# A change to a kernel

A Trainium2 kernel in raw Bass. Each change is traced through the code before it is run; then its result is given, and at the end why.

## The inputs

From the reference program:

~~~python
D_MODEL = 1024
BATCH = 1
SEQ = 512
DEPTH = 2
BLOCK = 128
EPS = 1e-6
HEAD_DIM = 64
SB_HEADS = 8
SW_HEADS = 8
SW_KV_HEADS = 2
SW_GROUP = SW_HEADS // SW_KV_HEADS
WINDOW = 128
SB_WIDTH = SB_HEADS * HEAD_DIM
SW_Q_WIDTH = SW_HEADS * HEAD_DIM
SW_KV_WIDTH = SW_KV_HEADS * HEAD_DIM
EVEN_SPLITS = [SB_WIDTH, SB_WIDTH, SB_WIDTH, SW_Q_WIDTH, SW_KV_WIDTH, SW_KV_WIDTH]
EVEN_IN_WIDTH = sum(EVEN_SPLITS)
EVEN_OUT_WIDTH = SB_WIDTH + SW_Q_WIDTH
REL_BUCKETS = 32
REL_MAX_DIST = 128
MLA_HEADS = 16
MLA_NOPE_DIM = 64
MLA_ROPE_DIM = 32
MLA_V_DIM = 64
MLA_Q_RANK = 384
MLA_KV_RANK = 256
MLA_DOWN_WIDTH = MLA_Q_RANK + MLA_KV_RANK + MLA_ROPE_DIM
ROPE_THETA = 10000.0
FFN_HIDDEN = -(-8 * D_MODEL // (3 * 256)) * 256
N_EVEN = (DEPTH + 1) // 2
N_ODD = DEPTH // 2
F32 = jnp.float32
DEPTH_2 = 1
MIX_DIM = D_MODEL
RWKV_HEADS = 8
RWKV_HEAD_DIM = 64
RWKV_DIM = RWKV_HEADS * RWKV_HEAD_DIM
LORA_W = 64
LORA_A = 64
LORA_G = 128
DIFF_HEADS = 4
DIFF_HEAD_DIM = 64
Q_BLOCK = 128
def setup_inputs(seed=0):
    out = dict(first_inputs(seed))
    for name, value in second_inputs(seed + 1).items():
        if name != "x":
            out[name + "_2"] = value
    return out
def setup_inputs(seed=0):
    import zlib
    import numpy as np
    out = dict(_drawn_inputs(seed))
    spreads = {}
    factors = {'even_sinks': 2.958,
     'mla_q_norm': 8.0,
     'mla_kv_norm': 7.014,
     'k_k_2': 8.0,
     'ln_x_b_2': 5.959,
     'lambda_q1_2': 4.301,
     'lambda_k1_2': 4.157,
     'lambda_q2_2': 5.789,
     'conv_b_2': 3.486}
    for name, (base, spread) in spreads.items():
        noise = np.random.default_rng([zlib.crc32(name.encode()), seed]).standard_normal(out[name].shape)
        drawn = base * np.exp(spread * noise) if base else spread * noise
        out[name] = __import__('jax').numpy.asarray(drawn.astype(out[name].dtype))
    for name, factor in factors.items():
        out[name] = (out[name] * factor).astype(out[name].dtype)
    return out
~~~

## The kernel

This version passes the check below. Parts that the changes do not touch are left out, as marked.

~~~python
from contextlib import ExitStack
import math
import numpy as np
import concourse.bass as bass
from concourse import mybir
F32 = mybir.dt.float32
F32R = mybir.dt.float32r
I32 = mybir.dt.int32
ACT = mybir.ActivationFunctionType
ALU = mybir.AluOpType
AX = mybir.AxisListType
P = 128
SEQ = 512
D = 1024
KT = D // P
ST = SEQ // P
# ... lines 17 to 25 left out
LAM_INIT = 0.8 - 0.6
LEVELS = 7
UW = 2048
CONST_COLS = {}
def constants():
    q = np.arange(P)[:, None]
    k = np.arange(P)[None, :]
    cols = []
    def put(name, a):
        full = np.zeros((P, a.shape[1]), np.float32)
        full[: a.shape[0]] = a
        at = sum(c.shape[1] for c in cols)
# ... lines 38 to 45 stand in the diff
    put("neg_suffix", np.where(q >= k, -1, 0).astype(np.float32))
    put("neg_ones", -np.ones((P, P), np.float32))
    strict = (q < k).astype(np.float32)
    incl = (q <= k).astype(np.float32)
    put("pair_masks", np.concatenate([strict, incl, strict, incl], 1))
    for level in range(LEVELS):
        b = 1 << level
        m = (q // (2 * b) == k // (2 * b)) & (q % (2 * b) < b) & (k % (2 * b) >= b)
        put(f"level{level}", -m.astype(np.float32))
    m = np.arange(384)
    rel = 255 - m
    ok = (rel >= 0) & (rel < 128)
    relf = np.maximum(rel, 1).astype(np.float32)
    large = 16 + (np.log(relf / np.float32(16)) / np.float32(math.log(8.0)) * np.float32(16)).astype(np.int32)
    large = np.minimum(large, 31)
    bucket = np.where(np.maximum(rel, 0) < 16, np.maximum(rel, 0), large)
    onehot = np.zeros((33, 384), np.float32)
# ... lines 63 to 67 left out
    put("buckets", onehot)
    freq = (np.float32(10000.0) ** (-np.arange(16, dtype=np.float32) / np.float32(16))).astype(np.float32)
    rot = np.zeros((P, 4), np.float32)
# ... lines 71 to 142 left out
def build(nc, d, out, scratch, stages):
    units, first = units_of(stages, d)
    NU = len(units)
    norm_use, sq_base, split_base, n_sq, n_split = {}, {}, {}, 0, 0
# ... lines 147 to 160 left out
    with ExitStack() as ctx:
        def sb(name, shape, dt=F32):
            return ctx.enter_context(nc.sbuf_tensor(name, shape, dt))
        def sem(name):
            return ctx.enter_context(nc.semaphore(name))
        bank = [ctx.enter_context(nc.psum_tensor(f"bank{i}", [P, 512], F32)) for i in range(8)]
        nconst = d["const_cols"].shape[1]
        con = sb("con", [P, nconst])
        X = sb("X", [P, KT, SEQ])
        XH = sb("XH", [P, KT, SEQ], F32R)
        XL = sb("XL", [P, KT, SEQ], F32R)
# ... lines 172 to 175 left out
        masks = sb("masks", [P, 2, P], F32R)
        vec = sb("vec", [P, 3 * P])
# ... lines 178 to 180 left out
        def C(name):
            at, n = CONST_COLS[name]
            return con[:, at:at + n]
        ident = C("ident")
# ... lines 185 to 196 left out
        vcol, vat = {}, 0
        for name, n in VECTORS:
            vcol[name] = vat
            vat += n
        def V(name, i):
            return vec[:, vcol[name] + i:vcol[name] + i + 1]
        w_loaded = [sem("w_loaded0"), sem("w_loaded1")]
        w_hi_ready = sem("w_hi_ready")
        w_lo_ready = sem("w_lo_ready")
        w_used = sem("w_used")
        setup_loaded = sem("setup_loaded")
        x_loaded = sem("x_loaded")
        consts_loaded = sem("consts_loaded")
        side_loaded = sem("side_loaded")
        turned = sem("turned")
        turned_out = sem("turned_out")
        setup_ready = sem("setup_ready")
        bias_row = sem("bias_row")
        bias_row_ready = sem("bias_row_ready")
        bias_out = sem("bias_out")
        bias_back = sem("bias_back")
        bias_turned = sem("bias_turned")
# ... lines 219 to 232 left out
        gains_ready = sem("gains_ready")
        kv_normed = sem("kv_normed")
        norm_hi = sem("norm_hi")
        norm_lo = sem("norm_lo")
# ... lines 237 to 241 left out
        lin_ready = sem("lin_ready")
# ... lines 243 to 340 left out
        xtok = region(4096, ST, D)
# ... lines 342 to 414 left out
        mu1 = small[:, 56:70]
        ka1 = small[:, 70:74]
# ... lines 417 to 420 left out
        tabx = small[0:33, 48:56]
        epsb = small[:, 154:158]
        subg = small[:, 158:159]
        eps2 = small[:, 159:160]
        gain12 = small[:, 160:168]
        gain1c = small[:, 168:176]
# ... lines 427 to 429 left out
        brow = Sb[:, 0, :]
# ... lines 431 to 434 left out
        def V3(i, c, tap, half):
            at = c0 + 44 * tap + 22 * half + c
            return vec[:, bass.ds(i * 2 + at, 1)]
        def VB(i, c, half):
            at = vcol["conv_b_2"] + 22 * half + c
            return vec[:, bass.ds(i * 2 + at, 1)]
        OT_TILES = {"even": 4, "mla": 8, "mix2": 4}
        OT_AT = {"even": 4, "mla": 0, "mix2": 4}
# ... lines 443 to 491 left out
        def wv(u, n, kt):
            return [w[:, u % 2, 0:kt * n].rearrange("p (t n) -> p t n", n=n) for w in (w_hi, w_lo)]
# ... lines 494 to 499 left out
            return {"even": (turned_out, 1 + p + 1), "ffn0": (lin_free, out_tiles("even") + p + 1),
                    "mla": (down_added, down_base["ffn0"] + p + 1), "ffn1": (lin_free, out_tiles("mla") + p + 1),
                    "pre": (down_added, down_base["ffn1"] + p + 1), "post": (lin_free, out_tiles("mix2") + p + 1),
                    "fpre": (normed_out, p + 1), "fpost": (down_ready, down_base["ffn2"] + p + 1)}[name]
# ... lines 504 to 528 left out
        def half_blocks(x, level, odd):
            b = 1 << level
            return x.rearrange("p (n e b) -> p n e b", e=2, b=b)[:, :, odd, :]
        GN = ((4, 5, 6), (0, 1, 7))
        SBOFF = {0: 0, 1: 512, 3: 896, 2: 1024}
        SBANK = {0: (0, 0), 1: (1, 0), 3: (1, 384), 2: (2, 0)}
# ... lines 535 to 543 stand in the diff
                sp.dma_start(dst, src).then_inc(w_loaded[slot], 16)
            def load_plain(u):
                if u >= 2:
# ... lines 547 to 554 stand in the diff
                    gate, up, _ = ffn_weights(stage[:4])
                    load_plain(u)
                    load_plain(u + 1)
                    with sp.Fori(1, HT // 2) as i:
                        for c, w in enumerate((gate, up)):
                            sp.wait_ge(w_lo_ready, i * 2 + (u + c - 1))
                            load((u + c) % 2, w[:, bass.ds(i * 256, 256)].rearrange("(t p) n -> p t n", p=P))
                    u += HT
                elif stage.startswith("ffn"):
                    down = ffn_weights(stage[:4])[2]
                    load_plain(u)
                    load_plain(u + 1)
                    with sp.Fori(1, 5) as i:
                        for c in range(2):
                            sp.wait_ge(w_lo_ready, i * 2 + (u + c - 1))
                            src = down[bass.ds(i * (4 * P) + c * 2 * P, 2 * P), :]
                            load((u + c) % 2, src.rearrange("(t p) n -> p t n", p=P))
                    load_plain(u + 10)
                    u += HT // 2
                else:
                    load_plain(u)
                    u += 1
            for k in range(KT):
                sp.wait_ge(turned_out, 9 + k + 1)
                sp.dma_start(out[0].rearrange("(a p) n -> p a n", p=P)[:, :, P * k:P * (k + 1)],
                             xtok[:, :, P * k:P * (k + 1)]).then_inc(stored, 16)
            sp.wait_ge(stored, 16 * KT)
        @block.gpsimd
        def _(pool):
# ... lines 584 to 588 left out
            def sum_squares(name):
                for k in range(sq_count(name) - (name == "post")):
# ... lines 591 to 597 left out
                    else:
                        pool.wait_ge(sq_used, summed(j))
                        pool.tensor_tensor(acc, acc, squares[:, j % 3, :], ALU.add).then_inc(sq_used, 1)
            pool.dma_start(sinks, d["even_sinks"].broadcast_to([P, 8])).then_inc(side_loaded, 16)
            pool.dma_start(tabx[0:32, :], d["rel_bias_table"]).then_inc(side_loaded, 16)
            pool.dma_start(posb.bitcast(I32), d["positions"].broadcast_to([P, SEQ])).then_inc(pos_loaded, 16)
            sum_squares("even")
            pool.wait_ge(bias_row_ready, 1)
            pool.dma_start(scratch, brow[0:8, 0:384]).then_inc(bias_out, 16)
# ... lines 607 to 610 left out
            for s in stages:
# ... lines 612 to 618 left out
                if s == "mla":
# ... lines 620 to 622 left out
                    for half in range(2):
                        for h in range(8):
# ... lines 625 to 627 left out
                            pool.tensor_tensor(qc[64:96, h, :], qc[64:96, h, :], rtmp[64:96, h % 2, :],
                                               ALU.add).then_inc(rope_done, 1)
                if s == "mix2":
# ... lines 631 to 640 left out
                    for n in range(NCH):
                        for level in range(1, LEVELS):
                            for g in range(2):
                                at = (n * (LEVELS - 1) + level - 1) * 2 + g
                                if level == 1 and g == 0:
                                    pool.wait_ge(rw_am, 8 * n + 8)
                                if at >= 2:
                                    pool.wait_ge(rw_t, at - 1)
# ... lines 649 to 652 left out
        def _(act):
# ... lines 654 to 680 left out
            def high(name, p):
                k = tile_at(name, p)
                act.wait_ge(*x_ready(name, p))
                act.activation(XH[:, k, :], X[:, k, :], ACT.Copy, scale=gain_of(name, k)).then_inc(norm_hi, 1)
# ... lines 685 to 701 left out
            def attention(name):
                A = ATT[name]
                groups, g0, h0 = A["list"], A["g0"], A["h0"]
                def evacuate(n):
                    g = g0 + n
                    h, gi, tiles = groups[n]
                    lo, hi = tiles[0][3], tiles[-1][3] + P * tiles[-1][2]
# ... lines 709 to 711 left out
                    act.activation(PTb[:, g % 2, lo:hi], bank[3 + g % 2][:, lo:hi], ACT.Copy).then_inc(at_pt, 1)
# ... lines 713 to 731 left out
            def stick_breaking():
# ... lines 733 to 741 left out
                def weights(h):
                    act.wait_ge(sb_sum, h + 1)
                    for b, (lo, n) in enumerate(((0, 512), (512, 512), (1024, 256))):
                        last = act.activation(SBL[:, h % 3, lo:lo + n], bank[3 * (h % 2) + b][:, 0:n], ACT.Exp)
# ... lines 746 to 755 left out
            def out_pair(t):
# ... lines 757 to 759 left out
                act.activation(XH[:, t, :], bank[6 + t % 2][:, :], ACT.Copy).then_inc(sb_ohi, 1)
            def residual(stage, name):
                for u in tok_units(stage):
                    split(u + 1)
                    for t in range(2):
                        mean_square(name, 2 * (u - first[stage]) + t)
                for k in range(KT):
                    if k < KT - 1:
# ... lines 768 to 779 stand in the diff
                reciprocal_root("even")
# ... lines 781 to 786 stand in the diff
            def ffn_hidden_split(s, u0, j):
                for c in range(2):
                    k = 2 * j + c
                    act.activation(XH[:, k % 4, :], hid[:, k, :], ACT.Copy).then_inc(hs_hi, 1)
            def ffn(s):
                u0, h0 = first[s + "_up"], hid_base[s]
# ... lines 793 to 853 left out
                if s == "ffn2":
# ... lines 855 to 857 left out
                    for k in range(KT):
                        act.wait_ge(turned, 9 + k + 1)
                        act.activation(xtok[:, :, P * k:P * (k + 1)], bank[k][:, :].rearrange("p (a n) -> p a n", n=P),
                                       ACT.Copy).then_inc(turned_out, 1)
            def mla():
# ... lines 863 to 874 left out
                for k, at in ((2, 4), (0, 5), (1, 6)):
                    act.wait_ge(lin_free, L + at)
                    square(sq_base["q"] + (1, 2, 0)[k], cq[:, k, :], 384.0 ** -0.5)
                    if at == 5:
                        for i in range(2):
                            act.wait_ge(kv_normed, i + 1)
                            act.wait_ge(xh_free, xh_freed["mla"] + 3 + i + 1)
                            act.activation(XH[:, 3 + i, :], cq[:, 3 + i, :], ACT.Copy).then_inc(norm_hi, 1)
                for k in range(3):
                    act.activation(XH[:, k, :], cq[:, k, :], ACT.Copy, scale=gain_of("q", k)).then_inc(norm_hi, 1)
                L = lin_base["mla"] + 6
                for half in range(2):
# ... lines 887 to 890 left out
                    for u in tok_units(f"mla_kv{half}"):
                        split(u + 1)
                        for t in range(4):
                            act.wait_ge(lin_ready, L + t + 1)
# ... lines 895 to 898 left out
                    for u in tok_units(f"mla_q{half}"):
                        split(u + 1)
                        for t in range(4):
                            h = 4 * (u - first[f"mla_q{half}"]) + t
                            act.wait_ge(lin_ready, L + h + 1)
# ... lines 904 to 908 left out
            def mix2():
                act.wait_ge(gains_ready, 1)
# ... lines 911 to 929 left out
                for u in tok_units("rwkv_in"):
                    split(u + 1)
                    for t in range(2):
                        j = 2 * (u - first["rwkv_in"]) + t
                        act.wait_ge(lin_free, L + j + 1)
                        act.activation(rwkv_tile(j), shift[:, j % 3, :], ACT.Identity,
                                       scale=mu1[:, j:j + 1]).then_inc(lin_act, 1)
# ... lines 937 to 941 left out
                for t in range(4):
                    act.wait_ge(rw_pre, 2 * t + 1)
                    act.activation(sgw[:, t, :], bank[2 + (2 * t) % 4][:, :], ACT.Sigmoid,
                                   bias=V("w_decay0_2", t)).then_inc(rw_sig, 1)
                    act.wait_ge(rw_pre, 2 * t + 2)
                    act.activation(aa[:, t, :], bank[2 + (2 * t + 1) % 4][:, :], ACT.Sigmoid,
                                   bias=V("w_iclr0_2", t)).then_inc(rw_sig, 1)
# ... lines 949 to 963 left out
                for n in range(NCH):
# ... lines 965 to 972 left out
                    for level in range(1, LEVELS):
                        for g in range(2):
                            at = (n * (LEVELS - 1) + level - 1) * 2 + g
                            act.wait_ge(rw_t, at + 1)
                            if at >= 2:
                                act.wait_ge(rw_xx, at - 1)
# ... lines 979 to 992 left out
                for t in range(4):
# ... lines 994 to 996 left out
                    act.activation(XH[:, t, :], Xi[:, t % 2, :], ACT.Copy).then_inc(gn_hi, 1)
                for u in tok_units("mix_out"):
                    split(u + 1)
                    for t in range(2):
                        mean_square("post", 2 * (u - first["mix_out"]) + t)
                reciprocal_root("post")
# ... lines 1003 to 1009 stand in the diff
        def _(dve):
            links = [0]
            def link(ins):
                links[0] += 1
                ins.then_inc(dve_link, 1)
                dve.wait_ge(dve_link, links[0])
            def split(u):
# ... lines 1017 to 1019 left out
                for (to, frm), (hi, _) in zip(split_pieces(u, w_raw, w_lo), split_pieces(u, w_raw, w_hi)):
                    last = dve.tensor_tensor(to, frm, hi.bitcast(F32), ALU.subtract)
                last.then_inc(w_lo_ready, 1)
            def low(name, p):
                k = tile_at(name, p)
                dve.wait_ge(norm_hi, split_base[name] + p + 1)
                dve.scalar_tensor_tensor(XL[:, k, :], X[:, k, :], gain_of(name, k), XH[:, k, :].bitcast(F32),
                                         ALU.mult, ALU.subtract).then_inc(norm_lo, 1)
# ... lines 1028 to 1030 left out
            def head_pairs_out(s, gain):
                for t in range(OT_TILES[s]):
                    dve.wait_ge(ot_hi, ot_base[s] + t + 1)
                    dst = XL[:, OT_AT[s] + t, :]
                    hi = XH[:, OT_AT[s] + t, :].bitcast(F32)
                    dve.scalar_tensor_tensor(dst, bank[t % 2][:, :], 1.0 if gain is None else gain, hi,
                                             ALU.mult, ALU.subtract).then_inc(ot_lo, 1)
            def attention(name):
# ... lines 1039 to 1101 left out
                for n, (h, gi, tiles) in enumerate(groups):
# ... lines 1103 to 1106 left out
            def stick_breaking():
                def softplus(h):
                    dve.wait_ge(sb_ln, h + 1)
                    for b, (lo, n) in enumerate(((0, 512), (512, 512), (1024, 256))):
                        last = dve.scalar_tensor_tensor(SBL[:, h % 3, lo:lo + n], bank[3 * (h % 2) + b][:, 0:n], 0.0,
                                                        SBL[:, h % 3, lo:lo + n], ALU.max, ALU.add)
                    last.then_inc(sb_sp, 1)
                def out_pair(t):
                    dve.wait_ge(sb_ohi, t + 1)
                    dve.tensor_tensor(XL[:, t, :], bank[6 + t % 2][:, :], XH[:, t, :].bitcast(F32),
# ... lines 1117 to 1120 left out
                    if h % 2 == 0 and h >= 4:
                        out_pair(h // 2 - 2)
                out_pair(2)
                out_pair(3)
            def even():
# ... lines 1126 to 1150 stand in the diff
                    j = u - first["even_qkv"]
                    if j == 0:
                        dve.wait_ge(rstd_ready, norm_use["even"] + 1)
                    if j == 4:
                        columns(1)
                    for t in range(2 if j < 4 else 4):
                        dve.wait_ge(lin_ready, L + 1)
                        b = bank[L % 4]
                        if j < 2:
                            dve.scalar_tensor_tensor(qTa[:, 2 * j + t, :], b[:, :], 0.125, rstd, ALU.mult, ALU.mult)\
                                .then_inc(lin_free, 1)
                        elif j < 4:
                            dve.tensor_tensor(kTa[:, 2 * (j - 2) + t, :], b[:, :], rstd, ALU.mult).then_inc(lin_free, 1)
                        else:
# ... lines 1165 to 1170 stand in the diff
                for t in range(4):
                    dve.wait_ge(lin_ready, L + 1)
                    dve.tensor_tensor(qTb[:, t, :], bank[L % 4][:, :], rstd, ALU.mult).then_inc(lin_free, 1)
                    L += 1
                split(qb[1] + 2)
                dve.wait_ge(lin_ready, L + 1)
                dve.tensor_tensor(kTb, bank[L % 4][:, :], rstd, ALU.mult).then_inc(lin_free, 1)
                L += 1
                for t in range(4):
                    dve.wait_ge(lin_ready, L + 1)
                    dve.tensor_scalar(vb[:, t, :], bank[L % 4][:, 0:P], rcol[:, t:t + 1], None, ALU.mult).then_inc(lin_free, 1)
                    L += 1
                for j in range(4):
                    dve.wait_ge(bias_turned, j + 2)
# ... lines 1185 to 1188 left out
                head_pairs_out("even", None)
                residual("even_out", L, "ffn0")
            def residual(stage, L, name):
                for u in tok_units(stage):
                    split(u + 1)
                    for t in range(2):
                        n = 2 * (u - first[stage]) + t
                        dve.wait_ge(lin_ready, L + n + 1)
                        dve.tensor_tensor(X[:, n, :], X[:, n, :], bank[(L + n) % 4][:, :], ALU.add).then_inc(lin_free, 1)
# ... lines 1198 to 1207 left out
            def ffn(s):
# ... lines 1209 to 1262 left out
                with dve.Fori(0, 4) as i:
                    for c in range(2):
# ... lines 1265 to 1268 left out
                        for e in range(2):
                            j = 2 * c + e
                            dve.wait_ge(hs_hi, i * 4 + (hs0 + j + 1))
                            dve.tensor_tensor(XL[:, j:j + 1, :], hid[:, bass.ds(i * 4 + (4 + j), 1), :],
                                              XH[:, j:j + 1, :].bitcast(F32), ALU.subtract).then_inc(hs_lo, 1)
# ... lines 1274 to 1285 left out
                if name == "pre":
                    dve.wait_ge(gains_ready, 1)
                for p in range(KT):
                    n = DOWN_ORDER[s][p]
                    dve.wait_ge(down_ready, down_base[s] + p + 1)
                    dve.tensor_tensor(X[:, n, :], X[:, n, :], bank[p][:, :], ALU.add).then_inc(down_added, 1)
# ... lines 1292 to 1294 left out
            def add_normed():
                dve.wait_ge(rstd_ready, norm_use["post"] + 1)
                dve.wait_ge(first_normed, KT)
                for k in range(KT):
# ... lines 1299 to 1301 left out
                    dve.tensor_tensor(X[:, k, :], X[:, k, :], Y2[:, k, :], ALU.add).then_inc(normed_out, 1)
# ... lines 1303 to 1305 left out
            def last_norm():
# ... lines 1307 to 1309 left out
                for k in range(KT):
# ... lines 1311 to 1314 left out
                    else:
                        dve.wait_ge(sq_used, summed(j0 + k))
                        dve.tensor_tensor(sq_acc, sq_acc, squares[:, (j0 + k) % 3, :], ALU.add).then_inc(sq_used, 1)
                dve.wait_ge(rstd_ready, norm_use["fpost"] + 1)
                dve.wait_ge(f_kept, 1)
                for k in range(KT):
# ... lines 1321 to 1324 left out
                    dve.tensor_tensor(X[:, k, :], X[:, k, :], Y2[:, k, :], ALU.add).then_inc(normed_out, 1)
            def taps(i, c, half, t):
                dve.wait_ge(cv_act, i * 4 + (t + 1))
                dve.scalar_tensor_tensor(cv[:, t, 1:SEQ], raw_u[:, t, 0:SEQ - 1], V3(i, c, 1, half), cv[:, t, 1:SEQ],
                                         ALU.mult, ALU.add).then_inc(cv_one, 1)
                dve.wait_ge(cv_one, i * 4 + (t + 1))
                dve.scalar_tensor_tensor(cv[:, t, 2:SEQ], raw_u[:, t, 0:SEQ - 2], V3(i, c, 0, half), cv[:, t, 2:SEQ],
                                         ALU.mult, ALU.add).then_inc(cv_done, 1)
            def lambda_sums():
# ... lines 1334 to 1337 left out
                dve.tensor_reduce(lam[:, 0:2], odt[:, 0:2, 0:64], AX.X, ALU.add).then_inc(lam_prod, 1)
            def rope_table():
                rot = C("rotary")
                freq, phase, turn, sign = (rot[64:128, j:j + 1] for j in range(4))
# ... lines 1342 to 1355 left out
            def mla():
                L = lin_base["mla"]
                for u in tok_units("mla_down"):
# ... lines 1359 to 1362 left out
                    for t in range(2):
                        dve.wait_ge(lin_ready, L + 1)
# ... lines 1365 to 1368 left out
                        else:
                            dve.wait_ge(rope_ready, 1)
                            turn = rtmp[64:128, 1, :]
# ... lines 1372 to 1376 left out
                            dve.tensor_tensor(krope[64:96, :], krope[64:96, :], rtmp[64:96, 0, :],
                                              ALU.add).then_inc(krope_ready, 1)
# ... lines 1379 to 1384 left out
                for n in range(5):
                    k = (3, 4, 0, 1, 2)[n]
                    dve.wait_ge(norm_hi, split_base["kv"] + n + 1)
                    hi = XH[:, k, :].bitcast(F32)
# ... lines 1389 to 1440 left out
                            dve.scalar_tensor_tensor(X[:, k, :], X[:, k, :], V("final_norm", k), rstd1,
                                                     ALU.mult, ALU.mult).then_inc(first_normed, 1)
# ... lines 1443 to 1490 left out
                dve.scalar_tensor_tensor(to[:, 1:SEQ], shift[:, j % 3, 0:SEQ - 1], V("mu_shift_2", j),
                                         to[:, 1:SEQ], ALU.mult, ALU.add).then_inc(shift_in, 1)
# ... lines 1493 to 1499 left out
                    link(dve.tensor_scalar(RT[:, 3, :], a, V("k_a_2", t), ka1[:, t:t + 1], ALU.mult, ALU.add))
# ... lines 1501 to 1503 left out
                        last = dve.tensor_tensor_scan(RT[:, 4, chunk(n)], C("ones"), sgw[:, t, chunk(n)], 0.0,
                                                      ALU.mult, ALU.add)
# ... lines 1506 to 1529 left out
            def rwkv_chunks():
                for n in range(NCH):
# ... lines 1532 to 1541 left out
                    for level in range(1, LEVELS):
                        for g in range(2):
                            at = (n * (LEVELS - 1) + level - 1) * 2 + g
# ... lines 1545 to 1553 left out
                    dve.tensor_tensor(y, y, bank[2][:, :].rearrange("p (t c) -> p t c", c=CH), ALU.add).then_inc(rw_yc, 1)
# ... lines 1555 to 1591 left out
            dve.wait_ge(setup_loaded, 32)
            dve.tensor_copy(identR[:, :], ident).then_inc(setup_ready, 1)
            dve.wait_ge(turned, 1)
            dve.tensor_copy(vec[:, :], bank[0][:, 0:3 * P]).then_inc(turned_out, 1)
            dve.wait_ge(turned_out, 1)
# ... lines 1597 to 1599 left out
        def _(pe):
            def mean_squares(name):
                if norm_use[name]:
                    pe.wait_ge(rstd_ready, norm_use[name])
                pe.wait_ge(sq_used, all_summed(name))
                pe.matmul(bank[7][:, :], C("ones"), sq_acc, start=True, stop=True).then_inc(ss_ready, 1)
# ... lines 1606 to 1610 left out
            def feature_tile(u, kt, n, cols, M, x0, L, first_k=True, last_k=True, release=False):
                hi, lo = wv(u, n, kt)
# ... lines 1613 to 1619 left out
            def feature_pair(u, n, cols, L, name):
                hi, lo = wv(u, n, KT)
                for p in range(KT):
                    k = tile_at(name, p)
                    pe.wait_ge(norm_lo, split_base[name] + p + 1)
                    for t in range(2):
                        for j, (w, x) in enumerate(((hi, XH), (hi, XL), (lo, XH))):
                            m = pe.matmul(bank[(L + t) % 4][:, :], cols[t](w, k), x[:, k, :],
                                          start=(p == 0 and j == 0), stop=(p == KT - 1 and j == 2))
                        if p == KT - 1:
                            m.then_inc(lin_ready, 1)
            def token_tile(u, kt, n, cols, N, x0, s, L):
                hi, lo = wv(u, n, kt)
# ... lines 1633 to 1642 left out
            def whole(c0):
                return lambda w, k: w[:, k, c0:c0 + P]
            def linear(stage, L, release=False):
                for u in tok_units(stage):
                    unit(u)
                    for t in range(2):
# ... lines 1649 to 1651 left out
                        m.then_inc(lin_ready, 1)
# ... lines 1653 to 1655 left out
            def tick(u, at=6):
                pe.matmul(bank[at][:, 0:2], identR[:, :], identR[:, 0:2], start=True, stop=True).then_inc(w_used, 1)
# ... lines 1658 to 1666 left out
            def attention(name):
# ... lines 1668 to 1682 left out
                def turn(n):
                    g = g0 + n
                    h, gi, tiles = groups[n]
                    pe.wait_ge(at_p, g + 1)
                    if g >= 2:
                        pe.wait_ge(at_pt, g - 1)
                    for i, k0, nk, c in tiles:
                        for j in range(nk):
                            s = slice(c + P * j, c + P * (j + 1))
                            m = pe.transpose(bank[3 + g % 2][:, s], Pb[:, g % 3, s], ident)
                    m.then_inc(at_t, 1)
# ... lines 1694 to 1716 left out
            def stick_breaking():
# ... lines 1718 to 1730 left out
                def suffix(h):
                    pe.wait_ge(sb_sp, h + 1)
                    for j in (0, 1, 3, 2):
                        bk, c = SBANK[j]
                        o = bank[3 * (h % 2) + bk]
                        for e in range(j, 4):
                            m = pe.matmul(o[:, c + P * (e - j):c + SEQ - P * j], C("neg_suffix" if e == j else "neg_ones"),
# ... lines 1738 to 1752 left out
                    suffix(h)
                    if h >= 1:
                        values(h - 1)
                    if h + 2 < 8:
                        z(h + 2)
# ... lines 1758 to 1768 stand in the diff
                        if j < 4:
                            m = feature_tile(u, KT, 256, whole(P * t), P, 0, L)
                        else:
                            m = token_tile(u, KT, 256, lambda w, k: w[:, k, :], 256, 0, t, L)
                        m.then_inc(lin_ready, 1)
# ... lines 1774 to 1785 stand in the diff
                    unit(u)
                    for t in range(4):
                        if part == 0:
                            free(L + t)
                        m = feature_tile(u, 4, 512, whole(P * t), P, 4 * part, L + t, first_k=(part == 0), last_k=(part == 1))
                        if part == 1:
                            m.then_inc(lin_ready, 1)
# ... lines 1793 to 1797 left out
                feature_tile(u, KT, 256, whole(0), P, 0, L).then_inc(lin_ready, 1)
                L += 1
                for t in range(4):
                    free(L)
                    token_tile(u, KT, 256, whole(P), P, 0, t, L).then_inc(lin_ready, 1)
# ... lines 1803 to 1806 left out
                for j in range(4):
                    pe.matmul(bank[3 + j][:, :], C("flip"), winrev[:, 2 * j:2 * j + 2, :], start=True, stop=True)\
                      .then_inc(bias_turned, 1)
# ... lines 1810 to 1815 left out
            def ffn(s):
                name = s if s != "ffn2" else "fpre"
                u0, h0 = first[s + "_up"], hid_base[s]
                def first_pair():
                    pe.wait_ge(w_lo_ready, u0 + 1)
                    hi, lo = wv(u0, 256, KT)
                    for k in range(KT):
                        pe.wait_ge(norm_lo, split_base[name] + k + 1)
# ... lines 1824 to 1831 left out
                def pair(i, part):
                    pe.wait_ge(w_lo_ready, i * 2 + (u0 + part + 1))
                    for c in range(2):
                        b = (4, 2)[part] + c
                        if c == 0:
# ... lines 1837 to 1840 left out
                            elif s != "ffn2":
                                pe.wait_ge(lin_free, out_tiles({"ffn0": "even", "ffn1": "mla"}[s]) + KT)
                        hi, lo = wv(u0 + part, 256, KT)
# ... lines 1844 to 1857 left out
                def down_unit(slot, start, stop, ready):
                    hi, lo = wv(slot, D, 2)
# ... lines 1860 to 1893 left out
                pe.matmul(bank[0][:, :], C("ones"), sq_acc, start=True, stop=True).then_inc(ss_ready, 1)
                for k in range(KT):
# ... lines 1896 to 1900 left out
                    m.then_inc(turned, 1)
            def mla():
                L = lin_base["mla"]
                pe.wait_ge(down_added, down_base["ffn0"] + 4)
                for u in tok_units("mla_down"):
# ... lines 1906 to 1914 left out
                    for t in ((1, 0) if i == 1 else (0, 1)):
                        free(L)
                        feature_tile(u, KT, 256, whole(P * t), P, 0, L, release=(i == 2 and t == 1))\
                            .then_inc(lin_ready, 1)
# ... lines 1919 to 1922 left out
                for half in range(2):
                    for u in tok_units(f"mla_kv{half}"):
                        unit(u)
                        if half == 0:
                            pe.wait_ge(norm_lo, split_base["kv"] + 2)
                        for t in range(4):
                            free(L)
                            feature_tile(u, 2, D, whole(P * t), P, 3, L).then_inc(lin_ready, 1)
# ... lines 1931 to 1933 left out
                        for t in range(4):
                            free(L)
                            token_tile(u, 2, D, lambda w, k: w[:, k, 512:1024], 512, 3, t, L)\
                                .then_inc(lin_ready, 1)
                            L += 1
                        tick(u)
                    for u in tok_units(f"mla_q{half}"):
                        unit(u)
                        if half == 0:
                            pe.wait_ge(norm_lo, split_base["q"] + 3)
                        for t in range(4):
                            free(L)
                            feature_tile(u, 3, 512, whole(P * t), P, 0, L).then_inc(lin_ready, 1)
# ... lines 1947 to 1960 left out
            def mix2():
                L = lin_base["mix2"]
                pe.wait_ge(down_added, down_base["ffn1"] + 4)
                for u in tok_units("diff_in"):
# ... lines 1965 to 1969 left out
                    for t in range((0, 2, 2, 2, 4, 4)[j]):
# ... lines 1971 to 1975 left out
                        m.then_inc(lin_ready, 1)
                        L += 1
                    tick(u)
                    if j == 0:
# ... lines 1980 to 1982 left out
                        pe.matmul(bank[5][:, :], C("ones"), sq_acc, start=True, stop=True).then_inc(ss_first, 1)
                        pe.matmul(bank[7][:, :], C("ones"), sq_acc2, start=True, stop=True).then_inc(ss_ready, 1)
# ... lines 1985 to 2029 left out
            def rwkv_chunks():
                for n in range(NCH):
# ... lines 2032 to 2053 left out
                    for level in range(1, LEVELS):
                        last_level = level == LEVELS - 1
                        def t_part(g):
                            at = (n * (LEVELS - 1) + level - 1) * 2 + g
                            pe.wait_ge(rw_lvl, at + 1)
                            if level == 1:
                                pe.wait_ge(rw_x0c, 2 * n + g + 1)
                            else:
                                pe.wait_ge(rw_xn, at - 1)
# ... lines 2063 to 2066 left out
                        def x_part(g):
                            at = (n * (LEVELS - 1) + level - 1) * 2 + g
                            pe.wait_ge(rw_tc, at + 1)
# ... lines 2070 to 2114 left out
            def group_norm():
                def mean_and_gate(t):
                    if t >= 2:
                        pe.wait_ge(gn_out, t - 1)
                    pe.matmul(bank[GN[t % 2][0]][:, :], C("half_ones"), vv[:, t, :], start=True, stop=True)\
# ... lines 2120 to 2124 left out
                for t in range(4):
                    if t < 3:
                        mean_and_gate(t + 1)
                    pe.wait_ge(gn_cent, t + 1)
                    pe.matmul(bank[GN[t % 2][1]][:, :], C("half_ones"), NS[:, t % 2, :], start=True, stop=True)\
                      .then_inc(gn_var, 1)
                pe.wait_ge(gn_lo, 4)
            pe.wait_ge(setup_loaded, 32)
# ... lines 2133 to 2145 stand in the diff
         "mla_w_down", "mla_q_norm", "mla_w_uq", "mla_kv_norm", "mla_w_ukv", "mla_w_o", "ffn_w_gate", "ffn_w_up",
         "ffn_w_down", "final_norm", "w_in_2", "w_decay_up_2", "w_iclr_up_2", "w_gate_up_2", "w_out_2", "w_up_2",
         "w_down_2"]
LAMBDAS = ("lambda_q1_2", "lambda_k1_2", "lambda_q2_2", "lambda_k2_2")
def kernel(**inputs):
# ... lines 2151 to 2153 left out
    arrays = {n: np.ascontiguousarray(inputs[n]) for n in NAMES}
    rows = [np.asarray(inputs[n]).reshape(-1, P) for n, _ in VECTORS]
    rows.append(np.zeros((3 * P - sum(r.shape[0] for r in rows), P), np.float32))
    arrays["vec_rows"] = np.concatenate(rows)
    arrays["lambdas"] = np.concatenate([np.asarray(inputs[n]).reshape(1, -1) for n in LAMBDAS], 1)
    arrays["const_cols"] = constants()
# ... lines 2160 to 2168 left out
~~~

## The check

Each version is built for the chip and then run in the instruction-level simulator with its race detector on. The run must end, and the outputs must be finite and agree with the reference within bounds. A version can fail by a data race, a semaphore race, a deadlock, NaN or inf, wrong values, a read of memory that it has not written, or a refusal by the build. The simulator fills memory that was never written with NaN and refuses most reads of bytes that still belong to an earlier tile.

## Change 1, to the kernel above

~~~diff
--- before.py
+++ after.py
@@ -38,8 +38,8 @@
         CONST_COLS[name] = (at, a.shape[1])
         cols.append(full)
     put("ident", np.eye(P, dtype=np.float32))
+    put("ones", np.ones((P, P), np.float32))
     put("flip", np.eye(P, dtype=np.float32)[::-1])
-    put("ones", np.ones((P, P), np.float32))
     put("half_ones", (q // 64 == k // 64).astype(np.float32))
     put("mask_qk", np.where(k > q, NEG, 0).astype(np.float32))
     put("mask_kq", np.where(k <= q, NEG, 0).astype(np.float32))
@@ -535,9 +535,8 @@
         block = ctx.enter_context(nc.Block())
         @block.sync
         def _(sp):
-            sp.dma_start(con[:, 0:P], d["const_cols"][:, 0:P]).then_inc(setup_loaded, 16)
+            sp.dma_start(con[:, 0:2 * P], d["const_cols"][:, 0:2 * P]).then_inc(setup_loaded, 16)
             sp.dma_start(vrow[:, :, :], d["vec_rows"].rearrange("(a p) n -> p a n", p=P)).then_inc(setup_loaded, 16)
-            sp.dma_start(xtok[:, :, :], d["x"][0].rearrange("(a p) n -> p a n", p=P)).then_inc(x_loaded, 16)
             def load(slot, src):
                 kt, n = src.shape[1], src.shape[2]
                 dst = w_raw[:, slot, 0:kt * n].rearrange("p (t n) -> p t n", n=n)
@@ -547,8 +546,12 @@
                     sp.wait_ge(w_lo_ready, u - 1)
                 load(u % 2, units[u][1])
             load_plain(0)
-            sp.dma_start(con[:, P:nconst], d["const_cols"][:, P:nconst]).then_inc(consts_loaded, 16)
-            u = 1
+            for f in range(KT):
+                sp.dma_start(xtok[:, :, P * f:P * (f + 1)],
+                             d["x"][0].rearrange("(a p) n -> p a n", p=P)[:, :, P * f:P * (f + 1)]).then_inc(x_loaded, 16)
+            load_plain(1)
+            sp.dma_start(con[:, 2 * P:nconst], d["const_cols"][:, 2 * P:nconst]).then_inc(consts_loaded, 16)
+            u = 2
             while u < NU:
                 stage = units[u][0]
                 if stage.endswith("_up"):
@@ -768,12 +771,9 @@
                         act.wait_ge(xh_free, xh_freed[name] + k + 1)
                     high(name, k)
             def even():
-                high("even", 0)
-                high("even", 1)
                 split(0)
-                for k in range(2, KT):
+                for k in range(KT):
                     high("even", k)
-                for k in range(KT):
                     mean_square("even", k)
                 qkv = tok_units("even_qkv")
                 split(qkv[0] + 1)
@@ -781,6 +781,7 @@
                 for u in qkv[1:] + tok_units("even_qb") + tok_units("even_kvb"):
                     split(u + 1)
                 stick_breaking()
+                act.wait_ge(side_loaded, 32)
                 attention("win")
                 head_pairs_out("even", None)
                 residual("even_out", "ffn0")
@@ -1003,7 +1004,6 @@
             exp_and_log()
             act.wait_ge(setup_ready, 1)
             act.wait_ge(turned_out, 1)
-            act.wait_ge(side_loaded, 32)
             for s in stages:
                 {"even": even, "mla": mla, "mix2": mix2}.get(s, lambda: ffn(s))()
         @block.vector
@@ -1126,25 +1126,11 @@
                 for f in range(KT):
                     dve.wait_ge(turned, f + 2)
                     dve.tensor_copy(X[:, f, :], bank[4 + f % 4][:, :]).then_inc(turned_out, 1)
-                    if f == 2:
+                    if f == 0:
                         split(0)
                     if f >= 1:
                         low("even", f - 1)
                 low("even", KT - 1)
-                dve.wait_ge(consts_loaded, 16)
-                dve.tensor_copy(masks[:, 0, :], C("mask_qk"))
-                dve.tensor_copy(masks[:, 1, :], C("mask_kq")).then_inc(setup_ready, 1)
-                dve.wait_ge(side_loaded, 32)
-                dve.memset(tabx[32:33, :], 1.0).then_inc(bias_row, 1)
-                at = vcol["final_norm"]
-                dve.tensor_scalar(gain1c, vec[:, at:at + KT], 1.0 / 32, None, ALU.mult)
-                at2 = vcol["ln_attn_pre_2"]
-                dve.tensor_tensor(gain12, vec[:, at:at + KT], vec[:, at2:at2 + KT], ALU.mult).then_inc(gains_ready, 1)
-                dve.tensor_scalar(subg, V("diff_subln_2", 0), 1.0 - LAM_INIT, None, ALU.mult)
-                dve.tensor_scalar(mu1, vec[:, vcol["mu_shift_2"]:vcol["mu_shift_2"] + 14], -1.0, 1.0, ALU.mult, ALU.add)
-                dve.tensor_scalar(ka1, vec[:, vcol["k_a_2"]:vcol["k_a_2"] + 4], -1.0, 1.0, ALU.mult, ALU.add)
-                dve.wait_ge(bias_turned, 1)
-                dve.tensor_copy(brow[0:8, 0:384], bank[3][0:8, 0:384]).then_inc(bias_row_ready, 1)
                 L = lin_base["even"]
                 for u in tok_units("even_qkv"):
                     split(u + 1)
@@ -1165,6 +1151,22 @@
                             dve.tensor_scalar(va[:, t, 256 * (j - 4):256 * (j - 3)], b[:, 0:256], rcol[:, t:t + 1], None,
                                               ALU.mult).then_inc(lin_free, 1)
                         L += 1
+                    if j == 0:
+                        dve.wait_ge(consts_loaded, 16)
+                        dve.tensor_copy(masks[:, 0, :], C("mask_qk"))
+                        dve.tensor_copy(masks[:, 1, :], C("mask_kq")).then_inc(setup_ready, 1)
+                        dve.wait_ge(side_loaded, 32)
+                        dve.memset(tabx[32:33, :], 1.0).then_inc(bias_row, 1)
+                        at = vcol["final_norm"]
+                        dve.tensor_scalar(gain1c, vec[:, at:at + KT], 1.0 / 32, None, ALU.mult)
+                        at2 = vcol["ln_attn_pre_2"]
+                        dve.tensor_tensor(gain12, vec[:, at:at + KT], vec[:, at2:at2 + KT], ALU.mult).then_inc(gains_ready, 1)
+                        dve.tensor_scalar(subg, V("diff_subln_2", 0), 1.0 - LAM_INIT, None, ALU.mult)
+                        dve.tensor_scalar(mu1, vec[:, vcol["mu_shift_2"]:vcol["mu_shift_2"] + 14], -1.0, 1.0, ALU.mult, ALU.add)
+                        dve.tensor_scalar(ka1, vec[:, vcol["k_a_2"]:vcol["k_a_2"] + 4], -1.0, 1.0, ALU.mult, ALU.add)
+                    if j == 1:
+                        dve.wait_ge(bias_turned, 1)
+                        dve.tensor_copy(brow[0:8, 0:384], bank[4][0:8, 0:384]).then_inc(bias_row_ready, 1)
                 qb = tok_units("even_qb")
                 split(qb[0] + 1)
                 split(qb[1] + 1)
@@ -1758,11 +1760,30 @@
                 values(7)
             def even():
                 L = lin_base["even"]
+                def turn(f):
+                    pe.wait_ge(x_loaded, 16 * (f + 1))
+                    if f >= 4:
+                        pe.wait_ge(turned_out, f - 2)
+                    for i in range(ST):
+                        m = pe.transpose(bank[4 + f % 4][:, P * i:P * (i + 1)], xtok[:, i, P * f:P * (f + 1)], ident)
+                    m.then_inc(turned, 1)
+                for f in range(3):
+                    turn(f)
                 for u in tok_units("even_qkv"):
                     j = u - first["even_qkv"]
                     unit(u)
                     if j == 0:
-                        feature_pair(u, 256, (whole(0), whole(P)), L, "even")
+                        hi, lo = wv(u, 256, KT)
+                        for k in range(KT):
+                            if k + 3 < KT:
+                                turn(k + 3)
+                            pe.wait_ge(norm_lo, split_base["even"] + k + 1)
+                            for t in range(2):
+                                for i, (w, x) in enumerate(((hi, XH), (hi, XL), (lo, XH))):
+                                    m = pe.matmul(bank[t][:, :], w[:, k, P * t:P * (t + 1)], x[:, k, :],
+                                                  start=(k == 0 and i == 0), stop=(k == KT - 1 and i == 2))
+                                if k == KT - 1:
+                                    m.then_inc(lin_ready, 1)
                         L += 2
                     for t in range((0, 2, 2, 2, 4, 4)[j]):
                         free(L)
@@ -1774,12 +1795,12 @@
                         L += 1
                     tick(u)
                     if j == 0:
+                        mean_squares("even")
+                    if j == 1:
                         pe.wait_ge(setup_ready, 2)
-                        mean_squares("even")
                         pe.wait_ge(bias_row, 1)
-                        pe.matmul(bank[3][0:8, 0:384], tabx, C("buckets")[0:33, :], start=True, stop=True)\
+                        pe.matmul(bank[4][0:8, 0:384], tabx, C("buckets")[0:33, :], start=True, stop=True)\
                             .then_inc(bias_turned, 1)
-                        pe.wait_ge(bias_row_ready, 1)
                     if j == 2:
                         columns("even")
                 for part, u in enumerate(tok_units("even_qb")):
@@ -2133,13 +2154,6 @@
             for j in range(3):
                 m = pe.transpose(bank[0][:, P * j:P * (j + 1)], vrow[:, j, :], ident)
             m.then_inc(turned, 1)
-            pe.wait_ge(x_loaded, 16)
-            for f in range(KT):
-                if f >= 4:
-                    pe.wait_ge(turned_out, f - 2)
-                for i in range(ST):
-                    m = pe.transpose(bank[4 + f % 4][:, P * i:P * (i + 1)], xtok[:, i, P * f:P * (f + 1)], ident)
-                m.then_inc(turned, 1)
             for s in stages:
                 {"even": even, "mla": mla, "mix2": mix2}.get(s, lambda: ffn(s))()
 NAMES = ["x", "positions", "attn_norm", "ffn_norm", "even_w_in", "even_sinks", "even_w_out", "rel_bias_table",
~~~

### Trace

1. Hunks in order.
 - `constants`: "ones" moves to second place (columns P..2P); "flip" becomes third.
 - `sync`: the `setup_loaded` load covers `con[:, 0:2P]`. The single `xtok` load becomes eight column loads, each adding 16 to `x_loaded`, after `load_plain(0)`. `load_plain(1)` is explicit, the rest of `con` follows, and `u = 2`.
 - ACT `even`: `split(0)` comes first, then `high` and `mean_square` alternate by k.
 - ACT: the `side_loaded` wait moves from the prologue to just before `attention("win")`.
 - DVE: `split(0)` moves to f == 0. The masks, gains and bias block moves into the `even_qkv` loop after j == 0 and j == 1, with the bias row in bank 4 instead of 3.
 - PE: the transposes become `turn(f)`, three ahead and then interleaved with j == 0's matmuls. `mean_squares` no longer waits on `setup_ready`. The bias matmul goes to bank 4 at j == 1, and the wait on `bias_row_ready` is dropped. The prologue loop is removed.

2. Constants. Does `ones` arrive before `mean_squares("even")`, which no longer waits for `setup_ready` 2? `CONST_COLS` comes from the order of `put`, so "ones" is at 128..256, inside `con[:, 0:2 * P]`. That load and `vrow` are the only printed increments of `setup_loaded`. PE has `pe.wait_ge(setup_loaded, 32)`, the total of both. "buckets" and "flip" are in the second load. DVE's wait on `consts_loaded` precedes the masks' `setup_ready` increment, and PE waits for `setup_ready` 2 at j == 1 before reading `C("buckets")`. Both constants are covered.

3. Weight units. `load_plain(1)` skips the `u >= 2` wait and writes slot 1, whereas unit 0 is in slot 0. `w_loaded` has one semaphore per slot, so these two loads do not share a count. The main loop starts at 2, so no unit is loaded twice. Unit 2 waits for `w_lo_ready` 1. This is sound.

4. The `x_loaded` semaphore. Writers:
   `for f in range(KT): sp.dma_start(xtok[:, :, P * f:P * (f + 1)], ...).then_inc(x_loaded, 16)`.
   No wait stands between the eight starts, so all eight may be in flight. Reader: `turn(f)`, with `pe.wait_ge(x_loaded, 16 * (f + 1))`.
   - f = 0: waits for 16, then reads columns 0..127 of each of the four token rows, the bytes of DMA 0.
   - f = 3: waits for 64, reads columns 384..511.
   - f = 7: waits for 128, the total of all eight, so this one is exact.

   Question: does 16 imply that DMA 0 has landed? Each DMA makes its 16 from as many as 16 SDMA engines that finish independently. If fifteen engines have finished DMA 0 and one of those has also finished DMA 1, the count is 16 while one engine's share of DMA 0 is still missing. The Trainium skill's DMA page states exactly this case: with two DMAs in flight on one semaphore, a wait for 16·(k+1) can pass before DMA k has fully landed, and it asks for one semaphore per in-flight slot. Sharing one issuing queue does not help, since that page says completion is not FIFO per issuing engine.

   Does another line order the data? Before `turn(0)` PE has waited for `setup_loaded` 32 only, which concerns other loads. For f = 1 to 6 the added waits are `turned_out` (DVE's copies of earlier tiles) and `norm_lo`; none follows from a particular x DMA. So the waits for f = 0 to 6 can be met by different increments, and PE's transposes may read `xtok` bytes being written. The earlier text had one DMA and one wait for 16, which was exact.

   Other shared counts printed differ: `setup_loaded` is awaited at 32 for two loads, `side_loaded` at 32 for two, `stored` at 16 * KT for all eight. Those are totals. The fault here is the intermediate values.

5. Is there a deadlock in the interleaving? PE issues turns 0, 1, 2 into banks 4, 5, 6, giving `turned` 2, 3, 4. DVE copies f = 0 at `turned` 2, does `split(0)`, copies f = 1, then `low("even", 0)`, which needs ACT's `high` 0. ACT does `split(0)` first, needing unit 0's load, which is issued before x.
   - PE k = 0 does `turn(3)` into bank 7, then waits for `norm_lo` 1.
   - k = 1 does `turn(4)`, which needs `turned_out` 2: the vector copy plus X0, so bank 4 is free.
   - k = 4 does `turn(7)`, which needs 5, so X3 has left bank 7.
   - k = 5 to 7 have no turn.

   No cycle appears. ACT's `mean_square` between highs needs square slots that Pool frees; Pool's sum waits on no PE line in what is printed, though parts are left out.

6. Accumulation banks. PE now writes `bank[0]` and `bank[1]` rather than `bank[(L + t) % 4]`. With `lin_base["even"]` at 0 they agree; its definition is left out. Bank 0 held the vector rows, but PE's first matmul follows `norm_lo` 1, and DVE's `low` comes after its `turned_out` 1 wait. The turns between matmuls go to banks 4 to 7, so `start` there clears no bits of banks 0 or 1.

7. Bias in bank 4 at j == 1. Its last reader is the copy of X4; PE has passed `norm_lo` 8, behind that copy. `mean_squares` writes bank 7, last read by the copy of X7, also behind `norm_lo` 8. For DVE's order: after j == 0 it needs `rstd_ready`, which follows PE's `mean_squares` at the end of j == 0, ahead of the j == 1 tiles. DVE then gives `setup_ready` 2 and `bias_row`; PE takes both at j == 1 and issues the matmul; DVE waits for `bias_turned` 1. No cycle. With the `bias_row_ready` wait gone, bank 4's next PE writer is the `C("flip")` matmul; PE's later `free` waits follow DVE instructions beyond that copy. The definition of `free` is left out.

8. The `side_loaded` move on ACT. Sinks belong to `attention("win")` in the printed code, and the wait precedes it. DVE keeps its own wait before writing `tabx[32:33]`.

9. Squares now run while later turns still read `xtok`. Whether the `squares` region overlaps `region(4096, ST, D)` is in omitted lines; no claim is made.

10. Weighing. Step 4 stands on printed lines: seven waits on one semaphore that increments of several unordered DMAs can meet, already at `turn(0)`, the first use of the data. The consequent stale read of `xtok` is the same fault's effect; the race detector should name the ambiguous wait first. Nothing else traced fails. The forecast is a semaphore race on `x_loaded`; the remaining doubt is whether the checker treats DMAs of one queue as finishing in order.

Verdict before the run: it fails with a semaphore race (chance of passing: 14 in 100).

### Result

The version failed with a semaphore race.

~~~text
SemaphoreRace: PE (I-5436) waits for semaphore $106 x_loaded >= 16, which can be met by SP (I-55) (incremented it to 16) and also by SP (I-62) (incremented it to 128): on hardware the wait may pass after either.
~~~

## Trying a fix

Step 4 found this fault: `x_loaded >= 16` is the wait of PE's `turn(0)`, and I-62, which brings the count to 128, is likely the eighth `xtok` load. Each load needs its own semaphore, awaited at 16; the column loads and interleaving can stay.

~~~diff
--- before.py
+++ after.py
@@ -206,5 +206,5 @@
         w_used = sem("w_used")
         setup_loaded = sem("setup_loaded")
-        x_loaded = sem("x_loaded")
+        x_loaded = [sem(f"x_loaded{f}") for f in range(KT)]
         consts_loaded = sem("consts_loaded")
         side_loaded = sem("side_loaded")
@@ -549,5 +549,5 @@
             for f in range(KT):
                 sp.dma_start(xtok[:, :, P * f:P * (f + 1)],
-                             d["x"][0].rearrange("(a p) n -> p a n", p=P)[:, :, P * f:P * (f + 1)]).then_inc(x_loaded, 16)
+                             d["x"][0].rearrange("(a p) n -> p a n", p=P)[:, :, P * f:P * (f + 1)]).then_inc(x_loaded[f], 16)
             load_plain(1)
             sp.dma_start(con[:, 2 * P:nconst], d["const_cols"][:, 2 * P:nconst]).then_inc(consts_loaded, 16)
@@ -1762,5 +1762,5 @@
                 L = lin_base["even"]
                 def turn(f):
-                    pe.wait_ge(x_loaded, 16 * (f + 1))
+                    pe.wait_ge(x_loaded[f], 16)
                     if f >= 4:
                         pe.wait_ge(turned_out, f - 2)
~~~

Each `x_loaded[f]` has one producer and an exact total of 16, so every `turn(f)` waits for its own columns. Seven semaphores are added. A left-out use of `x_loaded` would break. The first race may hide another, likely where `columns("even")` reuses a bank without the dropped `bias_row_ready` wait, or where squares overlap `xtok`. Passing remains more likely than failing. Chance of passing: 71 in 100.

The patched version passed the check.

The run confirms that the race on `x_loaded` is gone and that no fault behind it shows in the simulator; the patched version was not run on a chip. The patch cures the fault: each turn waits for its own slice. It gives up seven more semaphores and no overlap in the code. The forecast's doubts about the bank of `columns("even")` and about the squares were guesses at left-out lines, which this run does not bear out.

## Why change 1 failed

The rule comes from the Trainium skill's DMA page: a DMA's count is the sum of engines that finish independently. Among DMA loads, an increment that a wait did not count is safe only when it is ordered after the wait or after the increments that the wait counted; a later `xtok` load was ordered after neither. Before the change, one load and one exact wait protected the transposes.

A chip would be exposed too: `pe.transpose` could read slices of `xtok` not yet landed. The page reports such stale reads on trn2; for this kernel that is not run.

The trace in hindsight. The forecast of the change was right, and by the right cause. Step 4 decided it.

Step 8 is false in "Sinks belong to `attention("win")` in the printed code": no printed ACT line reads `sinks`; only Pool's load of them is printed, so that closure rested on left-out lines.

Step 4 is also inexact where it gives `turned_out` and `norm_lo` as the added waits for f = 1 to 6. The `turned_out` wait stands only under `if f >= 4`, and PE's first `norm_lo` wait comes after `turn(3)`, so turns 1 to 3 have neither; the conclusion is unchanged. Step 7 says DVE needs `rstd_ready` after j == 0, but the wait stands inside DVE's j == 0 pass, before it reads those tiles; its order still holds.

Step 6 assumed the value of `lin_base["even"]`, and steps 5, 7 and 9 leaned on omitted lines, each saying so. The result settles step 10's doubt for this wait: the checker does not treat the increments that these DMAs of one queue make to `x_loaded` as landing in order. Since the patched version passes with the change's other edits in place, the doubts in steps 5, 6, 7, 8 and 9 close for the simulator only.

To carry over. When one DMA load is split into several that share a semaphore, check every wait below the full total: such a wait is exact only where every increment that it does not count is ordered after the wait or after the increments that it counts. A semaphore for each load, awaited at that load's full count, avoids the question.
